# A change to a kernel

A Trainium2 kernel in Tile. Each change is traced through the code before it is run; then its result is given, and at the end why.

## The inputs

From the reference program:

~~~python
D_MODEL = 1024
BATCH = 1
SEQ = 256
DEPTH = 2
DEC_BATCH = 1
DEC_SEQ = 2048
PAST_LEN = 512
GRID_W = 64
N_MIXERS = 2
N_CONV_LAYERS = (DEPTH + 1) // 2
N_NA_LAYERS = DEPTH // 2
CONV_WIDTH = D_MODEL
CONV_K = 31
N_HEADS = 16
HEAD_DIM = D_MODEL // N_HEADS
NA_WIDTH = N_HEADS * HEAD_DIM
NA_ROW_WIN = 8
NA_COL_WIN = 16
Q_BLOCK = 128
EPS = 1e-6
NEG_INF = -1e30
kernel_name = 'hybrid_conv_natten_prefix_dit_step'
_drawn_inputs = setup_inputs
def setup_inputs(seed: int = 0) -> dict:
    key = jax.random.key(seed)
    ks = jax.random.split(key, 20)
    f32 = jnp.float32
    nrm = lambda k, shape, s: jax.random.normal(k, shape, f32) * s
    return {
        'x_prompt': nrm(ks[0], (BATCH, SEQ, D_MODEL), 1.0),
        'x_sample': nrm(ks[1], (DEC_BATCH, DEC_SEQ, D_MODEL), 1.0),
        'c': nrm(ks[2], (DEC_BATCH, D_MODEL), 1.0),
        'cache_k': nrm(ks[3], (DEC_BATCH, N_NA_LAYERS, PAST_LEN, N_HEADS, HEAD_DIM), 1.0),
        'cache_v': nrm(ks[4], (DEC_BATCH, N_NA_LAYERS, PAST_LEN, N_HEADS, HEAD_DIM), 1.0),
        'c_ctx': nrm(ks[5], (D_MODEL,), 1.0),
        'norm_g': 1.0 + nrm(ks[6], (DEPTH, D_MODEL), 0.02),
        'ada_w': nrm(ks[7], (DEPTH, D_MODEL, 3 * D_MODEL), 0.5 * D_MODEL ** -0.5),
        'ada_b': nrm(ks[8], (DEPTH, 3 * D_MODEL), 0.02),
        'conv_w_in': nrm(ks[9], (N_CONV_LAYERS, D_MODEL, 3 * CONV_WIDTH), D_MODEL ** -0.5),
        'conv_dw_w': nrm(ks[10], (N_CONV_LAYERS, CONV_K, CONV_WIDTH), CONV_K ** -0.5),
        'conv_dw_b': nrm(ks[11], (N_CONV_LAYERS, CONV_WIDTH), 0.02),
        'conv_ln_g': 1.0 + nrm(ks[12], (N_CONV_LAYERS, CONV_WIDTH), 0.02),
        'conv_ln_b': nrm(ks[13], (N_CONV_LAYERS, CONV_WIDTH), 0.02),
        'conv_w_out': nrm(ks[14], (N_CONV_LAYERS, CONV_WIDTH, D_MODEL), CONV_WIDTH ** -0.5),
        'na_w_in': nrm(ks[15], (N_NA_LAYERS, D_MODEL, 4 * NA_WIDTH), D_MODEL ** -0.5),
        'na_rpb': nrm(ks[16], (N_NA_LAYERS, N_HEADS, 2 * NA_ROW_WIN - 1, 2 * NA_COL_WIN - 1), 0.1),
        'na_w_out': nrm(ks[17], (N_NA_LAYERS, NA_WIDTH, D_MODEL), NA_WIDTH ** -0.5),
        'final_g': 1.0 + nrm(ks[18], (D_MODEL,), 0.02),
    }
def setup_inputs(seed=0):
    import zlib
    import numpy as np
    out = dict(_drawn_inputs(seed))
    spreads = {}
    factors = {'cache_k': 5.229,
     'cache_v': 4.376,
     'norm_g': 2.965,
     'conv_dw_b': 8.0,
     'conv_ln_g': 8.0,
     'conv_ln_b': 8.0,
     'na_rpb': 64.0,
     'final_g': 8.202}
    for name, (base, spread) in spreads.items():
        noise = np.random.default_rng([zlib.crc32(name.encode()), seed]).standard_normal(out[name].shape)
        drawn = base * np.exp(spread * noise) if base else spread * noise
        out[name] = __import__('jax').numpy.asarray(drawn.astype(out[name].dtype))
    for name, factor in factors.items():
        out[name] = (out[name] * factor).astype(out[name].dtype)
    return out
~~~

## The kernel

This version passes the check below. Parts that the changes do not touch are left out, as marked.

~~~python
import itertools
from contextlib import ExitStack
import numpy as np
import concourse.bass as bass
import concourse.tile as tile
from concourse import mybir
from concourse._compat import with_exitstack
from concourse.masks import make_identity
F32 = mybir.dt.float32
F32R = mybir.dt.float32r
BF16 = mybir.dt.bfloat16
AF = mybir.ActivationFunctionType
ALU = mybir.AluOpType
AX = mybir.AxisListType
P = 128
D = 1024
NK = D // P
NPR = 256
NSA = 2048
NTOK = NPR + NSA
TAPS = 31
HALF = TAPS // 2
GAP = NPR + HALF
VCOLS = GAP + NSA
EPS = 1e-6
NH = 16
DH = 64
GW = 64
KR = 8
# ... lines 30 to 35 stand in the diff
BIAS_LEN = (BIAS_ROWS - 1) * BIAS_COLS + 48
RPB_PAD = 256
RPB_PITCH = NH * BIAS_ROWS * BIAS_COLS + 2 * RPB_PAD
KEY_ROWS = [(0, 11), (4, 15), (12, 15), (20, 12)]
JFIRST = [0, 1, 3, 4]
JKIND = [0, 1, 1, 2]
JBIAS = [16, 8, 8, 0]
GKIND = [0, 1, 1, 2]
class Kern:
    def __init__(self, ctx, tc, io):
        self.tc, self.nc, self.io = tc, tc.nc, io
        self.ctx = ctx
        self.cp = ctx.enter_context(tc.tile_pool(name="consts", bufs=1))
        self.dr = ctx.enter_context(tc.tile_pool(name="scratch", bufs=1, space=bass.MemoryType.DRAM))
        d = lambda name, shape: self.dr.tile(shape, F32, name=name, tag=name)
        self.zc_d = d("zc_d", [D, NTOK])
        self.vc_d = d("vc_d", [D, VCOLS])
        self.x1_d = d("x1_d", [NTOK, D])
        self.qh_d = d("qh_d", [D, NTOK])
        self.ql_d = d("ql_d", [D, NTOK])
# ... lines 56 to 64 left out
        self.gate_d = d("gate_d", [2, 2, D])
        self.rpb_d = d("rpb_d", [P + 1, RPB_PITCH])
    def round_pool(self, out, src):
        self.nc.gpsimd.tensor_scalar(out=out, in0=src, scalar1=1.0, scalar2=1.0, op0=ALU.mult, op1=ALU.mult)
    def rest_pool(self, lo, src, hi):
        self.nc.gpsimd.tensor_tensor(out=lo, in0=src, in1=hi.bitcast(F32), op=ALU.subtract)
    def rest_dve(self, lo, src, hi):
        self.nc.vector.tensor_tensor(out=lo, in0=src, in1=hi.bitcast(F32), op=ALU.subtract)
    def t4(self, dt, name, shape=None):
        return self.sp.tile(shape or [P, NK, P], dt, tag="t4", name=name)
    def st(self, dt, name, shape):
        return self.sp.tile(shape, dt, tag="st", name=name)
    def slot(self, dt, name, shape, late=True):
        return self.sp.tile(shape, dt, tag="slot", name=name) if late else self.rp.tile(shape, dt, tag="slot", name=name, bufs=3)
    def mm_bank(self, name, tag="mm"):
        return self.ps.tile([P, 512], F32, tag=tag, name=name)
    def tok_rows(self, src, t0, n):
        return (self.io["x_prompt"] if src == "p" else self.io["x_sample"])[0, t0 : t0 + n, :]
    def col(self, src, t0):
        return t0 if src == "p" else NPR + t0
    def constants(self):
        nc, cp, io = self.nc, self.cp, self.io
        self.ident = cp.tile([P, P], F32, tag="ident", name="ident")
# ... lines 88 to 90 left out
        self.mhalf = cp.tile([P, 1], F32, tag="mhalf", name="mhalf")
# ... lines 92 to 94 left out
        for i, (nm, r) in enumerate(names):
            v = io[nm] if nm == "c_ctx" else io[nm][r]
            nc.sync.dma_start(rows[NK * i : NK * i + NK, :], v.rearrange("(k p) -> k p", p=P))
        nc.scalar.activation(rows[0 : 2 * NK, :], rows[0 : 2 * NK, :], AF.Silu)
        pt = self.mm_bank("vec_ps")
        nr = NK * len(names)
        nc.tensor.transpose(pt[:, :nr], rows, self.ident[:nr, :nr])
        self.vecs = cp.tile([P, len(names), NK], F32, tag="vecs", name="vecs")
        nc.vector.tensor_copy(self.vecs.rearrange("p a k -> p (a k)"), pt[:, :nr])
        self.cs = cp.tile([P, NK, 2], F32, tag="cs", name="cs")
        nc.vector.tensor_copy(self.cs, self.vecs[:, 0:2, :].rearrange("p g k -> p k g"))
        self.norm_g = [self.vecs[:, 2, :], self.vecs[:, 3, :]]
        self.dw_b, self.ln_g, self.ln_b = (self.vecs[:, i, :] for i in (4, 5, 6))
        wrow = self.slot(F32, "dw_rows", [TAPS, D])
        nc.sync.dma_start(wrow, io["conv_dw_w"][0])
        self.dw = cp.tile([P, NK, TAPS], F32, tag="dw", name="dw")
        pt = self.mm_bank("dw_ps")
        for k in range(NK):
            nc.tensor.transpose(pt[:, TAPS * k : TAPS * k + TAPS], wrow[:, k * P : k * P + P], self.ident[:TAPS, :TAPS])
        nc.vector.tensor_copy(self.dw.rearrange("p k t -> p (k t)"), pt[:, : NK * TAPS])
# ... lines 115 to 151 stand in the diff
    def rms_scale(self, xt, name):
        nc = self.nc
        junk = self.st(BF16, name + "_sq", [P, D])
        r = self.sm.tile([P, 1], F32, tag="r", name=name + "_r")
        nc.scalar.activation(junk, xt, AF.Square, accum_out=r)
        nc.gpsimd.tensor_scalar(out=r, in0=r, scalar1=1.0 / D, scalar2=EPS, op0=ALU.mult, op1=ALU.add)
        nc.gpsimd.tensor_tensor(out=r, in0=r, in1=self.mhalf, op=ALU.pow)
        return r
    def unit_rms(self, xt, name):
# ... lines 161 to 170 stand in the diff
        for k in range(NK):
            pt = self.mm_bank(f"{name}_t{k}", "tr")
# ... lines 173 to 180 stand in the diff
            yield True
        rest(*before)
    def hblock(self, layer, src, t0, n, late):
        name = f"h{layer}_{src}{t0}"
        if n == 512:
            hi, lo = (self.slot(F32R, f"{name}_{s}", [P, NK, n], late) for s in ("hi", "lo"))
        else:
            if layer and (src == "p" or t0 == 768):
                both = self.xp.tile([P, 2, NK, n], F32R, tag="x", name=f"{name}_hl", bufs=1)
            else:
                both = self.slot(F32R, f"{name}_hl", [P, 2, NK, n], late)
            hi, lo = both[:, 0], both[:, 1]
        return src, t0, n, hi, lo
    def layer0_blocks(self, parts, rest):
        blocks = [self.hblock(0, *part, part[1] in (512, 1024)) for part in parts]
        todo = [(b, s) for b in blocks for s in range(0, b[2], 256)]
        def scaled(b, s):
            src, t0 = b[:2]
            xts = []
            for a in (t0 + s, t0 + s + P):
                xt = self.t4(F32, f"x_{src}{a}", [P, D])
                self.nc.sync.dma_start(xt, self.tok_rows(src, a, P))
                xts.append(self.unit_rms(xt, f"n0_{src}{a}"))
            return xts
        ahead = scaled(*todo[0])
        for i, (b, s) in enumerate(todo):
            xts = ahead
            if i + 1 < len(todo):
                ahead = scaled(*todo[i + 1])
            self.modulated(xts, 0, 0 if b[0] == "p" else 1, b[3], b[4], s, f"m0_{b[0]}{b[1] + s}", rest)
        return blocks
    def weight(self, w, c0, name):
        nc = self.nc
        return self.halves(w[:, c0 : c0 + P].rearrange("(k p) n -> p k n", p=P), [P, NK, P], name)
    def raw(self, src, shape, name):
        t = self.sp.tile(shape, F32, tag="raw", name=name)
        self.nc.sync.dma_start(t, src)
        return t
    def halves(self, src, shape, name):
        raw = self.raw(src, shape, name + "_w")
        hi, lo = self.t4(F32R, name + "_wh", shape), self.t4(F32R, name + "_wl", shape)
        with self.tc.high_priority():
            self.nc.scalar.copy(hi, raw)
            self.rest_pool(lo, raw, hi)
        return hi, lo
    def project(self, out, w, h):
        wh, wl = w
        hh, hl = h
        for k in range(NK):
# ... lines 230 to 328 stand in the diff
        work = lambda t: self.t4(F32, nm + t) if early or wide else self.xp.tile([P, NK, P], F32, tag="ln", name=nm + t, bufs=4)
        bank = lambda t: self.mm_bank(nm + t, "tr") if early else self.pc.tile([P, 512], F32, tag="ln", name=nm + t, bufs=2)
        v = work("_v")
        c = t0 if src == "p" else GAP + t0
        nc.sync.dma_start(v, self.vc_d[:, c : c + P].rearrange("(k p) t -> p k t", p=P))
        c = self.col(src, t0)
        zs = self.zc_d[:, c : c + P].rearrange("(k p) t -> p k t", p=P)
        if wide:
            z = self.raw(zs, [P, NK, P], nm + "_z")
        else:
            z = work("_z")
            nc.sync.dma_start(z, zs)
        def total(x, name):
            t = self.sm.tile([P, P], F32, tag="s", name=f"{nm}_{name}")
            nc.vector.tensor_reduce(out=t, in_=x.rearrange("p k t -> p t k"), axis=AX.X, op=ALU.add)
            return t
        spread = lambda x: x.unsqueeze(1).broadcast_to([P, NK, P])
        yield
        s1 = total(v, "s1")
        yield
        pm = bank("_mu")[:, :P]
        nc.tensor.matmul(pm, self.ones, s1, start=True, stop=True)
# ... lines 351 to 369 left out
        yield
        nc.scalar.activation(z, z, AF.Silu)
        yield
        nc.vector.tensor_tensor(out=v, in0=v, in1=spread(pr), op=ALU.mult)
        yield
        for k in range(NK):
            nc.scalar.activation(v[:, k, :], v[:, k, :], AF.Silu, scale=self.ln_g[:, k : k + 1], bias=self.ln_b[:, k : k + 1])
            if k == 3:
                yield
        yield
        nc.vector.tensor_tensor(out=v, in0=v, in1=z, op=ALU.mult)
        yield
        yh, yl = self.t4(F32R, nm + "_yh"), self.t4(F32R, nm + "_yl")
        self.round_pool(yh, v)
        self.rest_pool(yl, v, yh)
        y.append((yh, yl))
    def conv_norm(self, src, t0, early=False):
        y = []
# ... lines 388 to 403 stand in the diff
        prepare = res is not None
        todo = [(src, t0 + s) for src, t0, n in blocks for s in range(0, n, P)][len(ready) :]
        def prefetch():
            if todo:
                ready.append(self.conv_norm(*todo.pop(0)))
        while len(ready) < 2:
            prefetch()
        for src, t0, n in blocks:
            if prepare:
                b = self.hblock(1, src, t0, n, False)
                res.append(b)
            g = 0 if src == "p" else 1
            for s in range(0, n, 256):
                xts = []
                for u in range(2):
                    a = t0 + s + u * P
                    prefetch()
                    yh, yl = ready.pop(0)
                    xt = self.t4(F32, f"x1_{src}{a}", [P, D])
                    nc.sync.dma_start(xt, self.tok_rows(src, a, P))
                    for h in range(2):
                        cs = slice(h * 512, h * 512 + 512)
                        pm = self.mm_bank(f"co_{src}{a}_{h}")
                        for k in range(NK):
                            nc.tensor.matmul(pm, yh[:, k, :], wh[k][:, cs], start=k == 0, stop=False)
                            nc.tensor.matmul(pm, yh[:, k, :], wl[k][:, cs], start=False, stop=False)
                            nc.tensor.matmul(pm, yl[:, k, :], wh[k][:, cs], start=False, stop=k == NK - 1)
                        o = self.st(F32, f"co_o{src}{a}_{h}", [P, 512])
                        with self.tc.high_priority():
                            nc.vector.tensor_tensor(out=o, in0=pm, in1=self.gate[g][:, cs], op=ALU.mult)
                        nc.vector.tensor_tensor(out=xt[:, cs], in0=xt[:, cs], in1=o, op=ALU.add)
                    c = self.col(src, a)
                    nc.sync.dma_start(self.x1_d[c : c + P, :], xt)
                    if prepare:
                        xts.append(self.unit_rms(xt, f"n1_{src}{a}"))
# ... lines 439 to 453 stand in the diff
            if i in norms:
                next(norms[i], None)
        def quarter(i, h, q, pm):
            yh, yl = out[i][0]
            cs = slice(h * 512, h * 512 + 512)
            for k in range(4 * q, 4 * q + 4):
                nc.tensor.matmul(pm, yh[:, k, :], wh[k][:, cs], start=k == 0, stop=False)
                nc.tensor.matmul(pm, yh[:, k, :], wl[k][:, cs], start=False, stop=False)
            for k in range(4 * q, 4 * q + 4):
                nc.tensor.matmul(pm, yl[:, k, :], wh[k][:, cs], start=False, stop=k == NK - 1)
        def residual(i, h, pm):
            src, a = names[i]
            cs = slice(h * 512, h * 512 + 512)
            o = self.st(F32, f"co_o{src}{a}_{h}", [P, 512])
            nc.vector.tensor_tensor(out=o, in0=pm, in1=self.gate[0 if src == "p" else 1][:, cs], op=ALU.mult)
            nc.vector.tensor_tensor(out=x1[i][:, cs], in0=x1[i][:, cs], in1=o, op=ALU.add)
        def more():
            if prep:
                next(prep[0], None) or prep.pop(0)
        last = None
        for i in range(len(tiles) + 2):
            src, a = names[i]
            run = i < len(tiles)
            if run:
# ... lines 478 to 491 stand in the diff
            norm(t)
            norm(before)
            scale = None
            if last:
                residual(*last)
            norm(t)
            more()
            if run:
                quarter(i, 0, 1, pm)
            norm(t)
            norm(before)
            norm(t)
            if last:
                scale = self.store_x1(i - 1, names[i - 1], x1, tiles, prep, res)
                last = None
            norm(before)
            if run:
                residual(i, 0, pm)
                more()
                pm = self.mm_bank(f"co_{src}{a}_1")
# ... lines 512 to 514 left out
            if run:
                quarter(i, 1, 1, pm)
                last = i, 1, pm
# ... lines 518 to 526 left out
    def store_x1(self, i, name, x1, tiles, prep, res):
        src, a = name
# ... lines 529 to 532 left out
        def scale():
# ... lines 534 to 537 left out
            if i % 2:
                h = res[-1]
                xts = [x1.pop(i - 1), x1.pop(i)]
                prep.append(self.modulated_steps(xts, 1, 0 if src == "p" else 1, h[3], h[4], s - P, f"m1_{src}{a - P}", self.rest_dve))
        return scale
    def layer1_block(self, src, t0, n, res):
# ... lines 544 to 546 left out
        for s in range(0, n, 256):
            xts = []
            for u in range(2):
                a = t0 + s + u * P
                xt = self.xp.tile([P, D], F32, tag="ln", name=f"x1r_{src}{a}", bufs=4)
# ... lines 552 to 557 left out
    def spread_bias(self):
        src = self.io["rpb_pad"]
        n = src.shape[0]
        dst = self.rpb_d.rearrange("q x -> (q x)")
# ... lines 562 to 564 left out
        src = self.rpb_d.rearrange("q x -> (q x)")
        off = RPB_PAD + (h * BIAS_ROWS + KR - 1 - 4) * BIAS_COLS + KC - 1 - 16
        return bass.AP(src.tensor, src.offset + off, [[RPB_PITCH, P], [1, BIAS_LEN]])
    def na_values(self, blocks, then):
        nc, io = self.nc, self.io
        w_in = io["na_w_in"][0]
# ... lines 571 to 581 left out
        ahead = weights(0)
# ... lines 583 to 599 left out
        nc, io = self.nc, self.io
        w_in = io["na_w_in"][0]
        todo = [(ct, part) for ct in range(NK) for part in (1, 0, 3)]
        weight = lambda ct, part: self.weight(w_in, part * D + ct * P, f"ni{blocks[0][0]}{blocks[0][1]}_{ct}_{part}")
        ahead = weight(*todo.pop(0))
        yield
        for ct in range(NK):
# ... lines 607 to 639 left out
        nm = f"v{c}_{src}{t0}"
# ... lines 641 to 718 left out
    def context_keys(self):
        nc, io = self.nc, self.io
        src = io["cache_k"][0, 0].rearrange("(u t) h d -> u t (h d)", t=P)
# ... lines 722 to 726 left out
        for ct in range(NK):
            pt = self.mm_bank(f"ck_t{ct}", "tr")
# ... lines 729 to 735 left out
    def context_values(self):
        nc = self.nc
        src = self.io["cache_v"][0, 0].rearrange("(u t) h d -> u t h d", t=P)
        for u in range(NCTX // P):
            raw = self.xp.tile([P, NH, DH], F32, tag="ln", name=f"cv{u}", bufs=4)
# ... lines 741 to 748 left out
    def gated_weights(self):
        nc = self.nc
        work = lambda name: self.xp.tile([P, D], F32, tag="ln", name=name, bufs=4)
        gate = [self.spread_row(work(f"gate1_{g}"), self.gate_d[1, g]) for g in range(2)]
        for k in range(NK):
            raw = work(f"w2_{k}")
            rows = slice(k * P, k * P + P)
            nc.sync.dma_start(raw, self.io["na_w_out"][0, rows, :])
            for g in range(2):
                for i in range(2):
                    cs = slice(512 * i, 512 * i + 512)
                    t, hi = (self.bp.tile([P, 512], dt, tag="out", name=f"w2_{k}{g}{i}{s}", bufs=4) for dt, s in ((F32, "t"), (F32R, "h")))
                    lo = t.bitcast(F32R)
                    nc.vector.tensor_tensor(out=t, in0=raw[:, cs], in1=gate[g][:, cs], op=ALU.mult)
                    nc.scalar.copy(hi, t)
                    self.rest_dve(lo, t, hi)
                    nc.sync.dma_start(self.w2_d[g, 0, rows, cs], hi.bitcast(F32))
                    nc.sync.dma_start(self.w2_d[g, 1, rows, cs], lo.bitcast(F32))
                    yield
    @staticmethod
    def weave(main, side, n):
        due = 0
        for _ in main:
            due += n
            while due >= 1:
                next(side, None)
                due -= 1
    def phase1(self):
        tc = self.tc
        with ExitStack() as c:
            late = c.enter_context(ExitStack())
            self.rp = late.enter_context(tc.tile_pool(name="rp", bufs=1, side="right"))
            self.sp = Tagged(c.enter_context(tc.tile_pool(name="sp", bufs=1)), {"slot": 4, "t4": 8, "raw": 2, "st": 7})
            self.sm = c.enter_context(tc.tile_pool(name="sm", bufs=3))
# ... lines 783 to 808 stand in the diff
                self.weave(self.na_values(A, lambda: None), prep, 2)
                for _ in itertools.chain(prep, self.layer1_block(*rest[0], B)):
                    pass
                late.close()
                side = itertools.chain(self.context_keys(), self.masked_bias(), self.gated_weights(), self.context_values())
                rest = self.na_rest(B)
                with tc.tile_pool(name="bp", bufs=1, side="right") as self.bp:
                    self.weave(self.na_values(B, lambda: next(rest)), side, 2)
                    self.weave(itertools.islice(rest, 21), side, 3.5)
                    for _ in side:
                        pass
                self.start_attention()
                for _ in rest:
                    pass
    def start_attention(self):
        self.ep = self.ctx.enter_context(self.tc.tile_pool(name="ep", bufs=1, side="right"))
# ... lines 825 to 836 left out
    def phase2(self):
        tc = self.tc
        with ExitStack() as c:
            bufs = {"w2": 4, "ck": 9, "cv": 9, "p": 3, "pt": 2, "st": 6, "y": 14, "x": 2, "row": 1}
            self.sp = Tagged(c.enter_context(tc.tile_pool(name="ap", bufs=1)), bufs)
            self.sm = c.enter_context(tc.tile_pool(name="asm", bufs=6))
            self.ps = c.enter_context(tc.tile_pool(name="aps", bufs=1, space=bass.MemoryType.PSUM))
            self.fg = None
            E = mybir.EngineType
            c.enter_context(tc.manual_schedule(engines={E.PE, E.Activation, E.DVE, E.Pool}))
            self.attention()
    def bank(self, tag, name, bufs, n=512):
        return self.ps.tile([P, n], F32, tag=tag, name=name, bufs=bufs)
    def attention(self):
        heads = self.sequence
        units = [(hd, j) for hd in heads for j in ([0] if hd.G is None else range(4))]
        self.late = {}
        self.chunks = []
# ... lines 855 to 857 left out
        order = {id(hd): i for i, hd in enumerate(heads)}
# ... lines 859 to 906 left out
        nm = f"a{G}_{h}"
# ... lines 908 to 934 left out
        src = self.qh_d[h * DH : h * DH + DH, a : a + n]
# ... lines 936 to 941 left out
        half = slice(DH, P) if odd else slice(0, DH)
# ... lines 943 to 946 left out
        nm = f"pa{hd.h}"
# ... lines 948 to 967 left out
        hd.pt = T("pt", [P, 2, 2, NPR], F32R, nm + "_pt")
# ... lines 969 to 978 left out
        nm = f"sa{G}_{h}_{j}"
# ... lines 980 to 1001 left out
        for part, w in ((0, P), (1, 8 * R)):
# ... lines 1003 to 1011 left out
        pt = hd.pt[j // 2]
        for part, w, t in ts:
# ... lines 1014 to 1021 left out
        pt, v, cv = hd.pt[pair], hd.v, hd.ctx[hd.h][1]
        c0 = JFIRST[2 * pair]
# ... lines 1024 to 1036 left out
        nm = f"{hd.G}_{hd.h}"
        if hd.b == 0:
            grp["of"] = T("st", [P, n], F32, nm + "_of")
        of = grp["of"]
        t = T("st", [P, n], F32, nm + "_t")
        nc.scalar.copy(t[own], o[other, :n])
        add = lambda: nc.vector.tensor_tensor(out=of[own], in0=o[own, :n], in1=t[own], op=ALU.add)
# ... lines 1044 to 1047 left out
        ct = hd.h // 2
# ... lines 1049 to 1095 left out
        base = 0 if G is None else NPR + G * 512
# ... lines 1097 to 1124 left out
    def evacuate(self):
        if self.full is None:
            return
        x, cs, pm, nm = self.full
        self.full = None
        o = self.T("st", [P, 512], F32, nm)
        self.nc.scalar.copy(o, pm)
        self.nc.gpsimd.tensor_tensor(out=x[:, cs], in0=x[:, cs], in1=o, op=ALU.add)
# ... lines 1133 to 1146 left out
        self.pt = {}
class Tagged:
    def __init__(self, pool, bufs):
        self.pool, self.bufs = pool, bufs
    def tile(self, shape, dt, tag, name):
        return self.pool.tile(shape, dt, tag=tag, name=name, bufs=self.bufs[tag])
# ... lines 1153 to 1187 left out
    io = {n[3:]: nc.dram_tensor(n, a.shape, mybir.dt.from_np(a.dtype), kind="ExternalInput").ap() for n, a in arrays.items()}
    for n, shape in _OUTS:
        io[n] = nc.dram_tensor(f"out_{n}", shape, F32, kind="ExternalOutput").ap()
# ... lines 1191 to 1194 left out
~~~

## The check

Each version is built for the chip and then run in the instruction-level simulator with its race detector on. The run must end, and the outputs must be finite and agree with the reference within bounds. A version can fail by a data race, a semaphore race, a deadlock, NaN or inf, wrong values, a read of memory that it has not written, or a refusal by the build. The simulator fills memory that was never written with NaN and refuses most reads of bytes that still belong to an earlier tile. Tile gives a tile its slot at its first write; tiles of one tag take their slots in the order in which the code first writes them, while other ready work may be reordered; a deadlock over slots is found when the kernel is built.

## Change 1, to the kernel above

~~~diff
--- before.py
+++ after.py
@@ -30,6 +30,11 @@
 KC = 16
 NCTX = 512
 POOL_TAPS = 10
+LAST_POOL_TAPS = 14
+TMP = 3
+W_DUE = 6.5
+W_DUE2 = 28
+LN_DUE = -10
 NEG = -1e30
 BIAS_ROWS = 2 * KR - 1
 BIAS_COLS = 2 * KC - 1
@@ -115,37 +120,35 @@
         self.shift = [cp.tile([P, 2, NK], F32, tag=f"shift{i}", name=f"shift{i}") for i in range(2)]
         self.gs = [cp.tile([P, 2, NK], F32, tag=f"gs{i}", name=f"gs{i}") for i in range(2)]
         self.carry = cp.tile([P, NK, TAPS - 1], F32, tag="carry", name="carry")
-    def ada_chunk(self, i, c):
-        nc = self.nc
-        w = self.slot(F32, f"adaw{i}_{c}", [P, NK, 512])
+    def ada_chunk(self, i, c, late=True):
+        nc = self.nc
+        w = self.slot(F32, f"adaw{i}_{c}", [P, NK, 512], late)
         nc.sync.dma_start(w, self.io["ada_w"][i][:, c * 512 : c * 512 + 512].rearrange("(k p) n -> p k n", p=P))
+        yield
         pm = self.mm_bank(f"ada_ps{i}_{c}")
         for k in range(NK):
             nc.tensor.matmul(pm[:2, :], self.cs[:, k, :], w[:, k, :], start=k == 0, stop=k == NK - 1)
         m = self.st(F32, f"adam{i}_{c}", [2, 512])
         nc.sync.dma_start(m, self.io["ada_b"][i][c * 512 : c * 512 + 512].unsqueeze(0).broadcast_to([2, 512]))
+        yield
         nc.vector.tensor_tensor(out=m, in0=pm[:2, :], in1=m, op=ALU.add)
-        return m
-    def ada_cols(self, i):
-        nc = self.nc
-        for c in range(4):
-            m = self.ada_chunk(i, c)
-            pt = self.mm_bank(f"adat_ps{i}_{c}", "tr")
-            for q in range(4):
-                nc.tensor.transpose(pt[:, 2 * q : 2 * q + 2], m[:, q * P : q * P + P], self.ident[:2, :2])
-            src = pt[:, :8].rearrange("p (q g) -> p g q", g=2)
-            k0 = 4 * (c % 2)
-            if c < 2:
-                nc.vector.tensor_copy(self.shift[i][:, :, k0 : k0 + 4], src)
-            else:
-                for g in range(2):
-                    nc.vector.scalar_tensor_tensor(
-                        out=self.gs[i][:, g, k0 : k0 + 4], in0=src[:, g, :], scalar=1.0,
-                        in1=self.norm_g[i][:, k0 : k0 + 4], op0=ALU.add, op1=ALU.mult)
-    def ada_gate(self, i):
-        for c in range(2):
-            m = self.ada_chunk(i, 4 + c)
-            self.nc.sync.dma_start(self.gate_d[i, :, c * 512 : c * 512 + 512], m)
+        yield
+        if c >= 4:
+            nc.sync.dma_start(self.gate_d[i, :, c * 512 - 2 * D : c * 512 - 2 * D + 512], m)
+            return
+        pt = self.mm_bank(f"adat_ps{i}_{c}", "tr")
+        for q in range(4):
+            nc.tensor.transpose(pt[:, 2 * q : 2 * q + 2], m[:, q * P : q * P + P], self.ident[:2, :2])
+        yield
+        src = pt[:, :8].rearrange("p (q g) -> p g q", g=2)
+        k0 = 4 * (c % 2)
+        if c < 2:
+            nc.vector.tensor_copy(self.shift[i][:, :, k0 : k0 + 4], src)
+        else:
+            for g in range(2):
+                nc.vector.scalar_tensor_tensor(
+                    out=self.gs[i][:, g, k0 : k0 + 4], in0=src[:, g, :], scalar=1.0,
+                    in1=self.norm_g[i][:, k0 : k0 + 4], op0=ALU.add, op1=ALU.mult)
     def spread_row(self, tile, row):
         self.nc.sync.dma_start(tile, row.unsqueeze(0).broadcast_to([P, D]))
         return tile
@@ -161,10 +164,21 @@
         r = self.rms_scale(xt, name)
         self.nc.gpsimd.tensor_scalar(out=xt, in0=xt, scalar1=r, scalar2=1.0, op0=ALU.mult, op1=ALU.mult)
         return xt
+    def unit_rms_steps(self, xt, name):
+        nc = self.nc
+        junk = self.st(BF16, name + "_sq", [P, D])
+        r = self.sm.tile([P, 1], F32, tag="r", name=name + "_r")
+        nc.scalar.activation(junk, xt, AF.Square, accum_out=r)
+        yield
+        nc.gpsimd.tensor_scalar(out=r, in0=r, scalar1=1.0 / D, scalar2=EPS, op0=ALU.mult, op1=ALU.add)
+        nc.gpsimd.tensor_tensor(out=r, in0=r, in1=self.mhalf, op=ALU.pow)
+        yield
+        nc.scalar.activation(xt, xt, AF.Copy, scale=r)
+        yield
     def modulated(self, *args):
         for _ in self.modulated_steps(*args):
             pass
-    def modulated_steps(self, xts, layer, g, hi, lo, c0, name, rest):
+    def modulated_steps(self, xts, layer, g, hi, lo, c0, name, rest, on_act=False):
         nc = self.nc
         n = P * len(xts)
         before = None
@@ -173,8 +187,12 @@
             for i, xt in enumerate(xts):
                 nc.tensor.transpose(pt[:, i * P : i * P + P], xt[:, k * P : k * P + P], self.ident)
             h = self.xp.tile([P, n], F32, tag="h", name=f"{name}_h{k}", bufs=3) if layer else self.st(F32, f"{name}_h{k}", [P, n])
-            nc.scalar.activation(h, pt[:, :n], AF.Identity, scale=self.gs[layer][:, g, k : k + 1], bias=self.shift[layer][:, g, k : k + 1])
-            self.round_pool(hi[:, k, c0 : c0 + n], h)
+            of = dict(scale=self.gs[layer][:, g, k : k + 1], bias=self.shift[layer][:, g, k : k + 1])
+            if on_act:
+                nc.scalar.activation(hi[:, k, c0 : c0 + n], pt[:, :n], AF.Identity, **of)
+            nc.scalar.activation(h, pt[:, :n], AF.Identity, **of)
+            if not on_act:
+                self.round_pool(hi[:, k, c0 : c0 + n], h)
             if before:
                 rest(*before)
             before = lo[:, k, c0 : c0 + n], h, hi[:, k, c0 : c0 + n]
@@ -230,99 +248,199 @@
             self.nc.tensor.matmul(out, wh[:, k, :], hh[:, k, :], start=k == 0, stop=False)
             self.nc.tensor.matmul(out, wh[:, k, :], hl[:, k, :], start=False, stop=False)
             self.nc.tensor.matmul(out, wl[:, k, :], hh[:, k, :], start=False, stop=k == NK - 1)
-    def conv_in(self, chunk, blocks, during=()):
+    def conv_layer(self, A, part_b):
         nc, io = self.nc, self.io
-        during = dict(during)
         w_in = io["conv_w_in"][0]
-        ns = sum(b[2] for b in blocks if b[0] == "s")
-        ncol = HALF + NPR + HALF + ns if chunk == 0 else 2 * HALF + ns + HALF
-        nout = ncol - 2 * HALF
-        v0 = 0 if chunk == 0 else VCOLS - nout
-        cut = (nout // 2 + 1) // 2 * 2
-        todo = [(ct, part) for ct in range(NK) for part in (1, 0, 2)]
-        ready = []
-        def prefetch():
-            if todo:
-                ct, part = todo.pop(0)
-                ready.append(self.weight(w_in, part * D + ct * P, f"ci{chunk}_{ct}_{part}"))
-        prefetch()
-        pend = []
-        for ct in range(NK):
-            if ct in during:
-                during[ct]()
-            u = self.up.tile([P, ncol], F32, tag="u", name=f"u{chunk}_{ct}", bufs=3)
-            pos = {}
+        events = []
+        at = lambda t, f: events.append((t, len(events), f))
+        B = []
+        sizes = [[b[:3] for b in A], part_b]
+        begin, free = [0.0], [0.0, 0.0]
+        for s in range(2 * NK):
+            begin.append(begin[-1] + 0.0102 * 3 * sum(b[2] for b in sizes[s // NK]))
+        def block(chunk, i):
+            return A[i] if chunk == 0 else B[i]
+        for s in range(2 * NK):
+            chunk, ct = divmod(s, NK)
+            blocks = sizes[chunk]
+            nb = len(blocks)
+            ns = sum(b[2] for b in blocks if b[0] == "s")
+            ncol = HALF + NPR + HALF + ns if chunk == 0 else 2 * HALF + ns + HALF
+            nout = ncol - 2 * HALF
+            v0 = 0 if chunk == 0 else VCOLS - nout
+            cut = (nout // 2 + 1) // 2 * 2
+            base = begin[s]
+            step = begin[s + 1] - base
+            pos = []
+            for src, t0, n in blocks:
+                p0 = HALF if src == "p" else 2 * HALF + (NPR + t0 if chunk == 0 else t0 - blocks[0][1])
+                pos.append(p0)
+            st = {}
+            def start(st=st, chunk=chunk, ct=ct, ncol=ncol):
+                u = st["u"] = self.up.tile([P, ncol], F32, tag="u", name=f"u{chunk}_{ct}", bufs=3)
+                if chunk == 0:
+                    nc.gpsimd.memset(u[:, 0:HALF], 0.0)
+                    nc.gpsimd.memset(u[:, HALF + NPR : 2 * HALF + NPR], 0.0)
+                else:
+                    nc.gpsimd.tensor_copy(u[:, 0 : 2 * HALF], self.carry[:, ct, :])
+                    nc.gpsimd.memset(u[:, ncol - HALF :], 0.0)
+            at(base - 1, start)
+            order = [(part, i) for part in (1, 0) for i in range(nb)]
+            if s == NK:
+                order = [(part, i) for i in range(nb) for part in (1, 0)]
+            order += [(2, i) for i in sorted(range(nb), key=lambda i: blocks[i][1] != 0 or blocks[i][0] == "p")]
+            t = base
+            seen = set()
+            for part, i in order:
+                src, t0, n = blocks[i]
+                if part not in seen:
+                    seen.add(part)
+                    nm = f"ci{chunk}_{ct}_{part}"
+                    wsrc = w_in[:, part * D + ct * P : part * D + ct * P + P].rearrange("(k p) n -> p k n", p=P)
+                    def load(st=st, part=part, nm=nm, wsrc=wsrc):
+                        st["raw", part] = self.raw(wsrc, [P, NK, P], nm + "_w")
+                    def hi(st=st, part=part, nm=nm):
+                        st["hi", part] = self.t4(F32R, nm + "_wh")
+                        nc.scalar.copy(st["hi", part], st["raw", part])
+                    def lo(st=st, part=part, nm=nm):
+                        st["lo", part] = self.t4(F32R, nm + "_wl")
+                        self.rest_pool(st["lo", part], st["raw", part], st["hi", part])
+                    at(t - 18, load)
+                    at(t - 9.5, hi)
+                    at(t - 8.4, lo)
+                def product(st=st, chunk=chunk, ct=ct, part=part, i=i, n=n):
+                    pm = st["pm", part, i] = self.mm_bank(f"ci_ps{chunk}_{ct}_{part}_{i}")
+                    self.project(pm[:, :n], (st["hi", part], st["lo", part]), block(chunk, i)[3:])
+                def evacuate(st=st, chunk=chunk, ct=ct, part=part, i=i, n=n, p0=pos[i], src=src, t0=t0):
+                    pm = st["pm", part, i]
+                    dst = st["u"][:, p0 : p0 + n]
+                    if part == 1:
+                        nc.scalar.activation(dst, pm[:, :n], AF.Sigmoid)
+                    elif part == 0:
+                        nc.vector.tensor_tensor(out=dst, in0=pm[:, :n], in1=dst, op=ALU.mult)
+                    else:
+                        z = self.st(F32, f"z{chunk}_{ct}_{i}", [P, n])
+                        nc.scalar.copy(z, pm[:, :n])
+                        c = self.col(src, t0)
+                        nc.sync.dma_start(self.zc_d[ct * P : ct * P + P, c : c + n], z)
+                at(t, product)
+                t += 0.0102 * n
+                at(t + 0.1, evacuate)
+            done = base + 2 * step / 3 + 0.8
             if chunk == 0:
-                nc.gpsimd.memset(u[:, 0:HALF], 0.0)
-                nc.gpsimd.memset(u[:, HALF + NPR : 2 * HALF + NPR], 0.0)
-                for b in blocks:
-                    pos[b[:2]] = HALF if b[0] == "p" else 2 * HALF + NPR + b[1]
-            else:
-                nc.gpsimd.tensor_copy(u[:, 0 : 2 * HALF], self.carry[:, ct, :])
-                nc.gpsimd.memset(u[:, ncol - HALF :], 0.0)
-                for b in blocks:
-                    pos[b[:2]] = 2 * HALF + b[1] - blocks[0][1]
-            for part in (1, 0, 2):
-                prefetch()
-                w = ready.pop(0)
-                for src, t0, n, hi, lo in blocks:
-                    pm = self.mm_bank(f"ci_ps{chunk}_{ct}_{part}_{src}{t0}")
-                    self.project(pm[:, :n], w, (hi, lo))
-                    dst = u[:, pos[src, t0] : pos[src, t0] + n]
-                    with self.tc.high_priority():
-                        if part == 1:
-                            nc.scalar.activation(dst, pm[:, :n], AF.Sigmoid)
-                        elif part == 0:
-                            nc.vector.tensor_tensor(out=dst, in0=pm[:, :n], in1=dst, op=ALU.mult)
-                        else:
-                            z = self.st(F32, f"z{chunk}_{ct}_{src}{t0}", [P, n])
-                            nc.scalar.copy(z, pm[:, :n])
-                            c = self.col(src, t0)
-                            nc.sync.dma_start(self.zc_d[ct * P : ct * P + P, c : c + n], z)
-            if chunk == 0:
-                nc.gpsimd.tensor_copy(self.carry[:, ct, :], u[:, ncol - 2 * HALF :])
-            a0 = self.conv_ops(chunk, ct, u, 0, cut, v0)
-            a1 = self.conv_ops(chunk, ct, u, cut, nout, v0)
-            h = len(a0) // 2
-            self.interleave(pend, a0[:h])
-            self.interleave(a0[h:], a1[:h])
-            pend = a1[h:]
-        self.interleave(pend, [])
-    @staticmethod
-    def interleave(a, b):
-        for i in range(max(len(a), len(b))):
-            for l in (a, b):
-                if i < len(l):
-                    l[i]()
-    def conv_ops(self, chunk, ct, u, c0, c1, v0):
-        nc = self.nc
-        n = c1 - c0
-        nm = f"cv{chunk}_{ct}_{c0}"
-        state = {}
-        def side():
-            acc = self.up.tile([P, n], F32, tag="side", name=nm + "_p", bufs=4)
-            nc.scalar.activation(acc, u[:, c0 : c0 + n], AF.Copy, scale=self.dw[:, ct, 0:1])
-            for t in range(1, POOL_TAPS):
-                tmp = self.up.tile([P, n], F32, tag="tmp", name=f"{nm}_p{t}")
-                nc.scalar.activation(tmp, u[:, c0 + t : c0 + t + n], AF.Copy, scale=self.dw[:, ct, t : t + 1])
-                nc.gpsimd.tensor_tensor(out=acc, in0=acc, in1=tmp, op=ALU.add)
-            state["side"] = acc
-            state["acc"] = self.pc.tile([P, 1024], F32, tag="acc", name=nm)[:, :n]
-        def tap(t):
-            def f():
-                first = t == POOL_TAPS
-                if first:
-                    side()
-                nc.vector.scalar_tensor_tensor(
-                    out=state["acc"], in0=u[:, c0 + t : c0 + t + n], scalar=self.dw[:, ct, t : t + 1],
-                    in1=state["side"] if first else state["acc"], op0=ALU.mult, op1=ALU.add)
-            return f
-        def store():
-            v = self.up.tile([P, n], F32, tag="side", name=nm + "_v", bufs=4)
-            with self.tc.high_priority():
-                nc.scalar.activation(v, state["acc"], AF.Identity, bias=self.dw_b[:, ct : ct + 1])
-            nc.sync.dma_start(self.vc_d[ct * P : ct * P + P, v0 + c0 : v0 + c1], v)
-        return [tap(t) for t in range(POOL_TAPS, TAPS)] + [store]
+                at(done, lambda st=st, ct=ct, ncol=ncol: nc.gpsimd.tensor_copy(self.carry[:, ct, :], st["u"][:, ncol - 2 * HALF :]))
+            last = s == 2 * NK - 1
+            npool = LAST_POOL_TAPS if last else POOL_TAPS
+            d = 0.0024 * cut
+            for half in range(2):
+                c0, c1 = (0, cut) if half == 0 else (cut, nout)
+                n = c1 - c0
+                nm = f"cv{chunk}_{ct}_{half}"
+                key = ("side", half)
+                def first(st=st, key=key, ct=ct, c0=c0, c1=c1, nm=nm):
+                    st[key] = self.up.tile([P, c1 - c0], F32, tag="side", name=nm + "_p", bufs=4)
+                    nc.scalar.activation(st[key], st["u"][:, c0:c1], AF.Copy, scale=self.dw[:, ct, 0:1])
+                side0 = done + half * (npool - 1) * d
+                at(side0 - (0 if half == 0 else 2.5), first)
+                for tap in range(1, npool):
+                    when = side0 + 0.6 + (tap - 1) * d
+                    def scaled(st=st, key=key, ct=ct, c0=c0, c1=c1, nm=nm, tap=tap):
+                        t = st[key, tap] = self.up.tile([P, c1 - c0], F32, tag="tmp", name=f"{nm}_p{tap}", bufs=TMP)
+                        nc.scalar.activation(t, st["u"][:, c0 + tap : c1 + tap], AF.Copy, scale=self.dw[:, ct, tap : tap + 1])
+                    def add(st=st, key=key, tap=tap):
+                        nc.gpsimd.tensor_tensor(out=st[key], in0=st[key], in1=st[key, tap], op=ALU.add)
+                    at(when - 1.5, scaled)
+                    at(when, add)
+                ready = side0 + (npool - 1) * d + 0.8
+                chain = done + (npool - 1) * d + 1 + half * step / 2
+                every = step / (TAPS - POOL_TAPS)
+                if last:
+                    chain = done + half * step / 2
+                    every = 2 * 0.0013 * cut
+                chain = max(chain, free[half])
+                every = min(every, step / (TAPS - POOL_TAPS)) if last else every * 0.96
+                taps = list(range(npool, TAPS))
+                for k, tap in enumerate(taps):
+                    def f(st=st, key=key, ct=ct, c0=c0, c1=c1, half=half, tap=tap, k=k, nm=nm, last=last):
+                        if k == 0:
+                            st["acc", half] = self.pc.tile([P, 1024], F32, tag="acc", name=nm)[:, : c1 - c0]
+                        acc = st["acc", half]
+                        u = st["u"][:, c0 + tap : c1 + tap]
+                        w = self.dw[:, ct, tap : tap + 1]
+                        if k == 0 and last:
+                            nc.vector.tensor_scalar(out=acc, in0=u, scalar1=w, scalar2=None, op0=ALU.mult)
+                            return
+                        nc.vector.scalar_tensor_tensor(out=acc, in0=u, scalar=w, in1=acc if k else st[key], op0=ALU.mult, op1=ALU.add)
+                    at(chain + k * every, f)
+                end = chain + len(taps) * every
+                if last:
+                    end = max(end, ready)
+                    def join(st=st, key=key, half=half):
+                        nc.vector.tensor_tensor(out=st["acc", half], in0=st[key], in1=st["acc", half], op=ALU.add)
+                    at(end, join)
+                def store(st=st, half=half, c0=c0, c1=c1, ct=ct, nm=nm, v0=v0):
+                    v = self.up.tile([P, c1 - c0], F32, tag="side", name=nm + "_v", bufs=4)
+                    nc.scalar.activation(v, st["acc", half], AF.Identity, bias=self.dw_b[:, ct : ct + 1])
+                    nc.sync.dma_start(self.vc_d[ct * P : ct * P + P, v0 + c0 : v0 + c1], v)
+                at(end + 0.3, store)
+                free[half] = end + 0.6
+        for i, (load, rms, first, every, gap) in enumerate(((begin[3], begin[3] + 14, begin[3] + 26, 3.0, 30), (begin[7] + 3, begin[7] + 14, begin[8] - 7.6, 0.95, 7.6))):
+            src, t0, n = part_b[i]
+            for pair in range(2):
+                shift = 0 if i else gap * pair
+                st = {}
+                def fetch(st=st, pair=pair, src=src, t0=t0):
+                    st["x"] = []
+                    for a in (t0 + 256 * pair, t0 + 256 * pair + P):
+                        x = self.t4(F32, f"x_{src}{a}", [P, D])
+                        nc.sync.dma_start(x, self.tok_rows(src, a, P))
+                        st["x"].append(x)
+                at(load + shift + 4 * pair, fetch)
+                for q in range(2):
+                    def norm(st=st, pair=pair, q=q, t0=t0):
+                        if q not in st:
+                            st[q] = self.unit_rms_steps(st["x"][q], f"n0_s{t0}_{pair}{q}")
+                        next(st[q])
+                    for k in range(3):
+                        at(rms + shift + 4 * pair * i + 3 * q + 2.5 * k, norm)
+                def begin_block(st=st, pair=pair, i=i):
+                    if pair == 0:
+                        B.append(self.hblock(0, *part_b[i], i == 0))
+                    b = B[i]
+                    st["gen"] = self.modulated_steps(st["x"], 0, 1, b[3], b[4], 256 * pair, f"m0_{b[0]}{b[1]}_{pair}", self.rest_dve, True)
+                t = first + gap * pair
+                at(t - 0.1, begin_block)
+                for k in range(NK + 1):
+                    at(t + k * every, lambda st=st: next(st["gen"], None))
+        end = begin[-1]
+        step = lambda g: lambda: next(g, None)
+        for j, (i, c) in enumerate([(0, 4), (0, 5)] + [(1, c) for c in range(6)]):
+            g = self.ada_chunk(i, c, j in (1, 2))
+            at(end + (-100, -80, -60, 0.1, 0.2, 7.2, 28.2, 35.2)[j], step(g))
+            for t in (0, 7.5, 9, 11):
+                at(end + 7 * j + t, step(g))
+        def gates():
+            self.gate = [self.spread_row(self.t4(F32, f"gate0_{g}", [P, D]), self.gate_d[0, g]) for g in range(2)]
+        at(end + 2, gates)
+        w = [[], []]
+        g = self.out_weight(self.io["conv_w_out"][0], "co", w)
+        for k in range(NK):
+            t = end + (W_DUE + 3 * k if k < 4 else W_DUE2 + 3 * k - 12)
+            at(t - 6, step(g))
+            at(t, step(g))
+        ready, norms = [], []
+        for j, t in enumerate((0, P)):
+            ready.append([])
+            g = self.norm_stages("p", t, ready[-1], True)
+            for k in range(18):
+                at(end + LN_DUE + 12 * j + 2.5 * k, step(g))
+        for j, t in enumerate((0, P)):
+            norms.append(([], None))
+            norms[-1] = norms[-1][0], self.norm_stages("s", t, norms[-1][0], wide=True)
+            at(end + LN_DUE + 60 + 3 * j, step(norms[-1][1]))
+        for _, _, f in sorted(events, key=lambda e: e[:2]):
+            f()
+        return w, ready, norms
     def norm_stages(self, src, t0, y, early=False, wide=False):
         nc = self.nc
         nm = f"ln_{src}{t0}"
@@ -388,16 +506,18 @@
         for _ in self.norm_stages(src, t0, y, early):
             pass
         return y[0]
-    def out_weight(self, w, name):
-        nc = self.nc
-        hi = [self.slot(F32R, f"{name}_h{i}", [P, NK // 2, D]) for i in range(2)]
-        lo = [self.slot(F32R, f"{name}_l{i}", [P, NK // 2, D]) for i in range(2)]
+    def out_weight(self, w, name, res):
+        nc = self.nc
         for k in range(NK):
+            if k % 4 == 0:
+                hi, lo = (self.slot(F32R, f"{name}_{s}{k}", [P, NK // 2, D]) for s in "hl")
             raw = self.raw(w[k * P : k * P + P, :], [P, D], f"{name}_raw{k}")
-            i, q = divmod(k, NK // 2)
-            nc.scalar.copy(hi[i][:, q, :], raw)
-            self.rest_pool(lo[i][:, q, :], raw, hi[i][:, q, :])
-        return [hi[k // 4][:, k % 4, :] for k in range(NK)], [lo[k // 4][:, k % 4, :] for k in range(NK)]
+            yield
+            nc.scalar.copy(hi[:, k % 4, :], raw)
+            self.rest_pool(lo[:, k % 4, :], raw, hi[:, k % 4, :])
+            res[0].append(hi[:, k % 4, :])
+            res[1].append(lo[:, k % 4, :])
+            yield
     def conv_out(self, w, blocks, ready, res=None):
         nc = self.nc
         wh, wl = w
@@ -439,15 +559,19 @@
                     yield
                 if prepare:
                     self.modulated(xts, 1, g, b[3], b[4], s, f"m1_{src}{t0 + s}", self.rest_dve)
-    def conv_out_pipeline(self, w, blocks, ready, ahead, res):
+    def conv_out_pipeline(self, w, blocks, ready, started, ahead, res):
         nc = self.nc
         wh, wl = w
         tiles = [(b, s) for b in blocks for s in range(0, b[2], P)]
         names = [(b[0], b[1] + s) for b, s in tiles] + list(ahead)
         norms, out, x1, prep = {}, {}, {}, []
         for i, y in enumerate(ready):
-            out[i] = [y]
+            out[i] = y
+        for i, (y, steps) in enumerate(started, len(ready)):
+            out[i], norms[i] = y, steps
         def norm(i, first=False):
+            if i in norms and first:
+                return
             if first and len(ready) <= i < len(names):
                 out[i] = []
                 norms[i] = self.norm_stages(*names[i], out[i], wide=True)
@@ -478,14 +602,15 @@
                 x1[i] = self.xp.tile([P, D], F32, tag="ln", name=f"x1_{src}{a}", bufs=4)
                 nc.sync.dma_start(x1[i], self.tok_rows(src, a, P))
             t, before = i + 2, i + 1
+            norm(t + 1, True)
+            if run:
+                pm = self.mm_bank(f"co_{src}{a}_0")
             if i == 0:
-                norm(t, True)
+                quarter(i, 0, 0, pm)
                 norm(t)
-            norm(t + 1, True)
             norm(t)
             norm(before)
-            if run:
-                pm = self.mm_bank(f"co_{src}{a}_0")
+            if 0 < i < len(tiles):
                 quarter(i, 0, 0, pm)
             norm(t)
             norm(before)
@@ -783,26 +908,19 @@
             self.ps = c.enter_context(tc.tile_pool(name="ps", bufs=2, space=bass.MemoryType.PSUM))
             with tc.tile_pool(name="convp", bufs=2) as self.up, tc.tile_pool(name="acc", bufs=2, space=bass.MemoryType.PSUM) as self.pc:
                 self.constants()
-                self.ada_cols(0)
+                for _ in itertools.chain(*(self.ada_chunk(0, k) for k in range(4))):
+                    pass
                 A = self.layer0_blocks([("p", 0, 256), ("s", 0, 512), ("s", 512, 512)], self.rest_dve)
-                B = []
-                self.conv_in(0, A, {4: lambda: B.extend(self.layer0_blocks([("s", 1024, 512)], self.rest_pool))})
-                with tc.high_priority():
-                    B += self.layer0_blocks([("s", 1536, 512)], self.rest_dve)
-                ready = []
-                self.conv_in(1, B, {7: lambda: ready.extend(self.conv_norm("p", t, True) for t in (0, P))})
-                self.ada_gate(0)
-                self.gate = [self.spread_row(self.t4(F32, f"gate0_{g}", [P, D]), self.gate_d[0, g]) for g in range(2)]
-                self.ada_cols(1)
-                self.ada_gate(1)
+                E = mybir.EngineType
+                ordered = {E.PE, E.Activation, E.DVE, E.Pool}
+                with tc.manual_schedule(engines=ordered):
+                    w, ready, norms = self.conv_layer(A, [("s", 1024, 512), ("s", 1536, 512)])
             with tc.tile_pool(name="extra", bufs=1) as self.xp, tc.tile_pool(name="lnps", bufs=1, space=bass.MemoryType.PSUM) as self.pc:
                 self.spread_bias()
-                w = self.out_weight(self.io["conv_w_out"][0], "co")
                 A, B = [], []
                 rest = [("s", 768, 256), ("s", 1024, 512), ("s", 1536, 512)]
-                E = mybir.EngineType
-                with tc.manual_schedule(engines={E.PE, E.Activation, E.DVE, E.Pool}):
-                    ready = self.conv_out_pipeline(w, [("p", 0, 256), ("s", 0, 512), ("s", 512, 256)], ready, [("s", 768), ("s", 896)], A)
+                with tc.manual_schedule(engines=ordered):
+                    ready = self.conv_out_pipeline(w, [("p", 0, 256), ("s", 0, 512), ("s", 512, 256)], ready, norms, [("s", 768), ("s", 896)], A)
                 out = self.conv_out(w, rest, ready)
                 self.weave(self.na_rest(A), out, 0.5)
                 prep = itertools.chain(out, *(self.layer1_block(*b, B) for b in rest[1:]))
~~~

### Trace

1. Hunks in order.
- Constants `LAST_POOL_TAPS`, `TMP`, `W_DUE`, `W_DUE2`, `LN_DUE`.
- `ada_chunk` becomes a generator: tags slot (sp or rp), st, mm, tr; `gate_d`, `shift`, `gs`.
- `unit_rms_steps`: tags st, r.
- `modulated_steps(on_act)`: ScalarE writes `hi` from `pt`.
- `conv_layer`: timed events; tags u (3), side (4), tmp (3), acc (2), raw (2), t4 (8), slot.
- `out_weight` becomes a generator: slot, raw.
- `conv_out_pipeline`: `started` norms, first `quarter` moved.
- `phase1`: `conv_layer` under `manual_schedule` for four engines.

2. Times. Step for A: 0.0102·3·1280 = 39.168; for B: 0.0102·3·1024 = 31.334. begin[3]=117.5, begin[7]=274.2, begin[8]=313.3, end=564.0. Chunk 0: ncol 1310, nout 1280, cut 640, d 1.536. Chunk 1: ncol 1069, nout 1039, cut 520, d 1.248. Both halves fit `[P, 1024]`.

3. Tap order, s=0. `done` = 26.9, after the last part-0 evacuation at 26.2. Half 0: `scaled` of tap 1 at 26.0 comes before `first` at 26.9 and before the evacuation at 26.2. Does it read unfinished `u`? It reads columns 1 to 641. Positions are p at 15..271, s0 at 286..798, s512 at 798..1310. Part 0 of s0 is evacuated at 13.06+2.61+5.22+0.1 = 21.0; the 26.2 evacuation covers 798 onward, so it is outside the range. Chunk 1: base+20.9+0.1 is the last evacuation (block 1, columns 542..1054); `done` = base+21.69, tap 1 `scaled` at done−0.9 = base+20.79, reading columns 1..521, clear of 542. Tap 2 is at base+22.04, after it. Closed with a small margin. Half 1 begins well after `done`.

4. Side before chain. Half 0: last add at done+0.6+8d, chain at done+9d+1. Half 1: last add at done+17d+0.6 = done+26.7 in chunk 0; chain = done+9d+1+step/2 = done+13.8+1+19.6 = done+34.4. Chunk 1: done+21.8 against done+27.9. Ordered. Last step: `join` at max(end, ready), after the adds; taps 0..13 plus 14..30 give 31.

5. acc, two slots. The chain lasts 0.96·step; `free[half]` = end+0.6 follows `store` at end+0.3, so a third acc is never written before a store. In the last step chains start at `free`. Sound.

6. u, three slots. u(s) is read until half 1 ends: base+26.9+34.4+37.6 = base+98.9; u(s+3) starts at base+117.5−1. At the change: s=7 ends 274.2+98.9 = 373.1, u(10) starts 313.3+62.7−1 = 375.0. s=6 ends 333.9, u(9) at 343.7. In chunk 1, s=8 half 1 waits `free` 373.7 (own value 313.3+21.7+27.9 = 362.9), lasts 30.1, ends 403.8; u(11) at 406.3. s=9 starts 404.4, ends 434.5; u(12) at 437.7. The lag shrinks 0.65 a step. Holds. `carry` is written at `done` of chunk 0, long before.

7. side, four slots. Half 0 side lives done to done+14.8; half 1 from done+11.3 to its chain start, delayed by up to 11 in chunk 1: s=8 half 1 side lives 343.7 to 373.7; s=9 half 0 from 366.3 to its chain (s=8 half 0: s=7 half 0 ends 353.5, start 354.1, end 384.2, so 384.8); s=9 half 1 from 375.0. Two long-lived plus `v` tiles: at most three or four. Last step: both sides until join, plus s=14 half 1 side and a `v`. s=15: done 554.4, half 1 first at 554.4+16.2−2.5 = 568.1. s=14 half 1 starts near 373.7+6·30.7 = 557.8, freeing its side. Peak three with `v`. Fits. tmp: `scaled` leads `add` by 1.5, two live of three.

8. raw, two slots. A raw lives t−18 to t−8.4, 9.6 long; parts are 13.06 or 10.44 apart. At s=8 the order is part 1 at 313.3, part 0 at 318.6, part 2 at 334.2: two overlap, previous part 2 (t=300.3) released at 291.9 before 295.3. In the tail: weight raws live 6 with spacing 3: load k at t−6, released at t; load k+2 at the same time t. Event order at equal time: the `step(g)` calls all advance one generator, so the sorted sequence is load0, copy0, load1, copy1; one raw live. 16 calls cover 16 yields. The two wide norms at end+50 and +53 take both raws for `z`; the last weight call is at end+28+21−12 = end+37, earlier. Those `z` are released in the pipeline; `norm(t + 1, True)` at i=0 returns for index 3, already started. The passing code also held indices 2 and 3 there.

9. slot in sp, four. A holds `_hl` (1) plus s512 hi, lo (2); s0 is in rp (2 of 3). B[0] with `late` true takes hi and lo from sp at 143.5: 3+2 = 5 against 4? `hblock(0,"p",0,256, late = 0 in (512,1024))` is false, so `_hl` is in rp: rp holds 3, sp holds 2, B[0] makes 4. B[1] goes to rp, first written at 305.7. rp is full until A's last products. Order for part 2 puts s0 first (key false), then p, s512: s=7 part 2 starts 300.3, s0 product issued at 300.3, p at 305.5. Both s0 slots free before 305.7 in PE order; evacuations do not read them. No cycle.

10. Tail slots. During chunk 1 sp holds B[0] (2), rp holds B[1] (2). ada j=0 to rp at end−100 (third slot), j=1,2 to sp (four full). Steps at end: j=0 matmul; j=3 load at end+0.1 and j=4 at end+0.2 in rp, freed by B[1] and j=0; j=5 at 7.2 takes the third. j=6 at 28.2 follows j=3 and j=4 matmuls at 21 and 28; j=7 at 35.2 follows. `out_weight` first write at end+3.5 in sp slots freed by B[0]; k=4 slots written at end+25 or later, after j=1,2 matmuls at 7 and 14. Calls: five per generator; c<4 has four yields, so the fifth writes `shift`/`gs`. Complete.

11. `gates` at end+2 reads `gate_d[0, g]`. Who has written it? j=0 (c=4): call 1 load, call 2 at end+0 matmul and bias DMA, call 3 at end+7.5 add, call 4 at end+9 the `dma_start(self.gate_d[...], m)`. j=1 writes at end+16. Both `ada_gate` calls are removed, so these are the only printed writers. The read is traced at end+2, before either write, so Tile records read then write, and `spread_row` copies never-written DRAM. Line 64's neighbours are left out but only declare scratch as far as `gate_d` shows: it is created on the printed line after them. The simulator fills it with NaN; the gate tiles carry NaN into `o = pm * self.gate[g]`, then x1 and every output.

12. Remaining places. t4, eight: at the tail two gates, early norms' `v`, `z`, `yh`, `yl` and work tiles in omitted lines; the count cannot be formed. The wide norms take `v` in t4 as well: 2 gates + 4 y + 2 v = 8, tight but filled exactly. mm, two banks: ada `pm` lives 7.5 with spacing 7, two live at most, after the last evacuation at end+0.1. tr: early norms share it; hold times are in omitted lines. The Trainium skill does not say whether ScalarE may write float32r from PSUM; `scalar.copy(hi, raw)` shows the output type.

13. Weighing. The read of `gate_d[0]` before its write is certain on every schedule, since trace order fixes it. A slot deadlock at build would come first but none was found, only possible in t4 or tr. The read moves unwritten DRAM, which is either reported as such or shows as NaN. Scratch is NaN-filled rather than owned by an earlier tile, so NaN is the likelier report. Forecast: failure by NaN.

Verdict before the run: it produces NaN or inf (chance of passing: 4 in 100).

### Result

The version produced NaN or inf.

~~~text
NonfiniteError: gate_d_74 has 131072 nan elements, 100%
~~~

## Trying a fix

Step 11 found this fault. The message's gate_d_74 names the scratch that `gates` reads at `end + 2`; 131072 is 128·1024, one `spread_row` broadcast, all NaN. A repair must trace `gates` after the second writer, chunk (0, 5), which stores at end+7+9 = end+16.

~~~diff
--- before.py
+++ after.py
@@ -422,5 +422,5 @@
         def gates():
             self.gate = [self.spread_row(self.t4(F32, f"gate0_{g}", [P, D]), self.gate_d[0, g]) for g in range(2)]
-        at(end + 2, gates)
+        at(end + 16.5, gates)
         w = [[], []]
         g = self.out_weight(self.io["conv_w_out"][0], "co", w)
~~~

At end+16.5 both halves of `gate_d[0]` have been stored at end+9 and end+16, so Tile orders the broadcasts after them. The gates take two t4 slots later than before, after the second early norm has begun; from there on the set of live t4 tiles should be the same, with 8 filled at the wide norms. The remaining risk is a slot deadlock in t4 or tr, which likely rests on left-out lines, or a later fault hidden by the NaN. Chance of passing: 86 in 100.

The patched version passed the check.

The run confirms that the later broadcasts find `gate_d[0]` written in the simulator, and the build that the slots suffice; the patched version was not run on a chip. The patch cures the fault and keeps the whole change. It gives up only the issue of the two loads before end+16. `gate_d[1]` needs no mending: its stores fall at end+51 and end+58, before `gated_weights` reads it. The forecast's t4 count rests on left-out lines.

## Why change 1 failed

Tile orders a read after the writes that were traced before it; a read traced first has no write to wait on. In `conv_layer` the sorted event times are the trace order, so they decide this. Before the change, `self.ada_gate(0)` stood directly before the same `spread_row` line and supplied both stores.

A chip would be harmed too (not run): the DMA would copy whatever HBM held there, and `in1=self.gate[g][:, cs]` would scale the layer-0 residual by it.

The trace in hindsight. Step 11 decided it, and its times hold: read at end+2, writes at end+9 and end+16. Its path through `o` and x1 is not borne out by the run, since the message names `gate_d` itself.

One clause of step 12 is false: the `pm` of j=0 is taken at end+0, before the last evacuation at end+0.1 and not after it. Two `mm` banks still suffice. In step 8 the load of each weight raw at t−6 and its release at t do not hold for every k: the calls advance one generator in sorted order, so raw 0 is released at end+3.5 and raw 1 is loaded at end+6.5. Its conclusion, one raw live, holds.

The failing version was built, and the patched version passed, so the slot deadlock left open for t4 and tr in steps 12 and 13 did not occur. Both were built with `on_act`, so the build accepts the ScalarE float32r write from PSUM that step 12 left open. Step 12 rested on left-out lines of `norm_stages`. Step 13 guessed NaN over a report of unwritten memory, and the message bears that out.

To carry over. When straight-line calls become generators stepped by timed events, count which call reaches each write of a tile or scratch tensor and compare its place in the sorted events with that of every read that needs it.
